# A change to a kernel

A Trainium2 kernel in Tile for eight cores. Each change is traced through the code before it is run; then its result is given, and at the end why.

## The inputs

From the reference program:

~~~python
D_MODEL = 1024
BATCH = 1
SEQ = 256
DEPTH = 1
DEC_BATCH = 1
DEC_SEQ = 512
PAST_LEN = 128
D_REC = 512
N_REC_HEADS = 8
REC_HEAD = D_REC // N_REC_HEADS
CONV_W = 4
CONV_LEFT = 2
LRU_C = 8.0
D_SGU = 512
N_SGU_HEADS = 8
SGU_HEAD = D_SGU // N_SGU_HEADS
CHUNK = 128
D_MIX = D_REC + D_SGU
D_IN = 2 * D_REC + 2 * D_SGU
N_GROUPS = 4
N_EXP_PER_GROUP = 4
N_EXPERTS = N_GROUPS * N_EXP_PER_GROUP
TOP_K = 2
D_EXPERT = 512
D_PLE = 256
EPS = 1e-6
kernel_name = "hymba_style_rglru_sgu_hiermoe_encoder"
~~~

The reference program's inputs, by name, type and shape, before any split over the cores:

~~~text
x_prompt: bfloat16 [1, 256, 1024]
x_sample: bfloat16 [1, 512, 1024]
p_prompt: bfloat16 [1, 1, 256, 256]
p_sample: bfloat16 [1, 1, 512, 256]
g_mix: bfloat16 [1, 1024]
w_in: bfloat16 [1, 1024, 2048]
conv_w: bfloat16 [1, 4, 512]
conv_b: bfloat16 [1, 512]
lru_w_a: bfloat16 [1, 2, 8, 64, 64]
lru_b_a: bfloat16 [1, 2, 512]
lru_w_x: bfloat16 [1, 2, 8, 64, 64]
lru_b_x: bfloat16 [1, 2, 512]
lru_lambda: bfloat16 [1, 2, 512]
sgu_ln_g: bfloat16 [1, 512]
sgu_ln_b: bfloat16 [1, 512]
sgu_w_s: bfloat16 [1, 8, 128, 128]
sgu_b_s: bfloat16 [1, 8, 128]
g_rec_out: bfloat16 [1, 512]
g_sgu_out: bfloat16 [1, 512]
w_out: bfloat16 [1, 1024, 1024]
g_ffn: bfloat16 [1, 1024]
w_router_group: bfloat16 [1, 1024, 4]
b_router_group: bfloat16 [1, 4]
w_router_expert: bfloat16 [1, 1024, 16]
b_router_expert: bfloat16 [1, 16]
w_exp_gate: bfloat16 [1, 16, 1024, 512]
w_exp_up: bfloat16 [1, 16, 1024, 512]
w_exp_down: bfloat16 [1, 16, 512, 1024]
g_ple: bfloat16 [1, 1024]
w_ple_gate: bfloat16 [1, 1024, 1024]
w_ple_proj: bfloat16 [1, 256, 1024]
g_final: bfloat16 [1024]
~~~

## The kernel

This version passes the check below. Lines that stand in the diff are not repeated here, as marked.

~~~python
import concourse.bass as bass
import concourse.tile as tile
from concourse import mybir
from concourse.masks import make_identity
F32 = mybir.dt.float32
BF = mybir.dt.bfloat16
ALU = mybir.AluOpType
AF = mybir.ActivationFunctionType
AX = mybir.AxisListType
GROUPS = [list(range(8))]
EPS = 1e-6
W = 28
HW = W // 2
NS = 8 * W
def input_shard_spec():
    c8 = ("core_a", "core_b", "hbm")
    return {
        "p_prompt": (None, None, c8, None),
        "p_sample": (None, None, c8, None),
        "conv_w": (None, None, c8),
        "conv_b": (None, c8),
        "lru_w_a": (None, None, c8, None, None),
        "lru_b_a": (None, None, c8),
        "lru_w_x": (None, None, c8, None, None),
        "lru_b_x": (None, None, c8),
        "lru_lambda": (None, None, c8),
        "sgu_ln_g": (None, c8),
        "sgu_ln_b": (None, c8),
        "sgu_w_s": (None, c8, None, None),
        "sgu_b_s": (None, c8, None),
# ... lines 31 to 48 stand in the diff
        tc.add_manual_dep(later.ins, earlier.ins.name,
                          mybir.DependencyInfo(mybir.DependencyClass.Sync, mybir.DependencyReason.DATA))
# ... lines 51 to 104 stand in the diff
        for hf in range(2):
            nc.sync.dma_start(wout[s_ * 64:s_ * 64 + 64, hf * 4:hf * 4 + 4], wo_v[s_][:, hf * 4:hf * 4 + 4])
# ... lines 107 to 128 stand in the diff
    wproj = T("wproj", [128, 2, 1024], BF)
    wple = T("wple", [128, 8, 1024], BF)
    def load_expert(dst, src, e, parts=2, after=None):
        v = ins[src][0, bass.ds(pid * 2 + e, 1)].rearrange("o (k p) n -> p (o k) n", p=128)
        n = v.shape[1] // parts
        for i in range(parts):
# ... lines 135 to 236 stand in the diff
        cc.wait_inc(cc.sems[0], 16, acquire=[st_all[:]])
    seqs = ((0, 256, 2), (256, 512, 260))
    xc = T("xc", [128, 768], BF)
    tr = T("tr", [128, 768])
    ti = T("ti", [128, 768])
    av = T("av", [128, 768])
# ... lines 243 to 285 stand in the diff
    nc.vector.tensor_tensor(var[:], sts[:, 6:12], var[:], ALU.subtract)
# ... lines 287 to 305 stand in the diff
        cc.wait_inc(cc.sems[0], 16, acquire=[mg[:]])
    gcf = T("gcf", [128, 8])
    nc.vector.tensor_copy(gcf[:], gcat[:])
    for r in range(8):
# ... lines 310 to 317 stand in the diff
        nc.tensor.matmul(pss[:], msq[:, r, :], bind[:], start=r == 0, stop=r == 7)
    sm = T("sm", [96, 2])
    nc.vector.tensor_scalar(sm[:], pss[:], 1.0 / 512, EPS, ALU.mult, ALU.add)
    s2 = T("s2", [96, 2])
    nc.gpsimd.tensor_tensor(s2[:], sm[:], mhalf[0:96, 0:2], ALU.pow)
    h = T("h", [96, 1024])
# ... lines 324 to 344 stand in the diff
        nc.vector.tensor_scalar(m[:], m[:], 1.0 / 1024, EPS, ALU.mult, ALU.add)
        r = T("r" + nm, [96, 1])
        nc.gpsimd.tensor_tensor(r[:], m[:], mhalf[0:96, 0:1], ALU.pow)
        return r
    r1 = rms(sq1, "f")
    pl = ps([96, 20])
    for k in range(8):
        nc.tensor.matmul(pl[:], hgT[:, k, :], wr[:, k, :], start=k == 0, stop=k == 7)
    lg = T("lg", [96, 20])
    nc.vector.scalar_tensor_tensor(lg[:], pl[:], r1[:], br[:], ALU.mult, ALU.add)
    gm = T("gm", [96, 2])
    nc.vector.tensor_reduce(gm[:, 0:1], lg[:, 0:4], AX.X, ALU.max)
    pen = T("pen", [96, 4])
    nc.vector.tensor_scalar(pen[:], lg[:, 0:4], gm[:, 0:1], -1e30, ALU.is_lt, ALU.mult)
    le = T("le", [96, 16])
    nc.vector.tensor_tensor(le[:].rearrange("p (g e) -> p g e", g=4), lg[:, 4:20].rearrange("p (g e) -> p g e", g=4),
                            pen[:].unsqueeze(2).to_broadcast([96, 4, 4]), ALU.add)
    m8 = T("m8", [96, 8])
    nc.vector.max(m8[:], le[:])
    mask = T("mask", [96, 16], BF)
    nc.vector.tensor_scalar(mask[:], le[:], m8[:, 1:2], None, ALU.is_ge)
    ppos = ps([96, 16])
    nc.tensor.matmul(ppos[:], utri[:], mask[:], start=True, stop=True)
    posm = T("posm", [96, 8, 2], BF)
    nc.vector.scalar_tensor_tensor(posm[:].rearrange("p d e -> p (d e)"), ppos[:], 1.0, mask[:], ALU.add, ALU.mult)
    t = T("t", [96, 1024], BF)
    nc.scalar.mul(t[:], hg[:], r1[:])
    P = T("P", [96, 2, 8, W], BF)
    for e in range(2):
        nc.vector.tensor_tensor(P[:, e], iota1[:].unsqueeze(1).to_broadcast([96, 8, W]),
                                posm[:, :, e:e + 1].to_broadcast([96, 8, W]), ALU.is_equal)
    xr = []
    for e in range(2):
        xs = T("xs%d" % e, [128, 8, 8, W], BF)
        for kk in range(4):
            pg = ps([128, 2, 8, W])
            for k in range(2):
                nc.tensor.matmul(pg[:, k].rearrange("p d w -> p (d w)"), t[:, (2 * kk + k) * 128:(2 * kk + k + 1) * 128],
                                 P[:, e].rearrange("p d w -> p (d w)"), start=True, stop=True)
            ev = nc.vector.tensor_copy if kk % 2 else nc.scalar.copy
            ev(xs[:, :, 2 * kk:2 * kk + 2, :].rearrange("p d k w -> p k d w"), pg[:])
        xe = T("xr%d" % e, [128, 8, 8, W], BF)
        with tc.collective(replica_groups=GROUPS, shared_outs=[xe[:]], sems=1) as cc:
            cc.remote_dma_broadcast_einops(xe[:].rearrange("p r k w -> p r (k w)"), xs[:].rearrange("p r k w -> p r (k w)"),
                                           remote_sem=cc.sems[0], rearrange="R P S F -> S P R F")
            cc.wait_inc(cc.sems[0], 16, acquire=[xe[:]])
        xr.append(xe)
    nc.vector.tensor_scalar(gm[:, 1:2], gm[:, 0:1], -1.0, None, ALU.mult)
    nm1 = T("nm1", [96, 1])
    nc.vector.tensor_scalar(nm1[:], m8[:, 0:1], -1.0, None, ALU.mult)
    ge = T("ge", [96, 4])
    gs = T("gs", [96, 1])
    nc.scalar.activation(ge[:], lg[:, 0:4], AF.Exp, bias=gm[:, 1:2], accum_out=gs[:])
    ex = T("ex", [96, 16])
    nc.scalar.activation(ex[:], le[:], AF.Exp, bias=nm1[:])
    sx = T("sx", [96, 16])
    es = T("es", [96, 1])
    nc.vector.scalar_tensor_tensor(sx[:], le[:], m8[:, 1:2], ex[:], ALU.is_ge, ALU.mult, accum_out=es[:])
    den = T("den", [96, 1])
    nc.vector.tensor_tensor(den[:], es[:], gs[:], ALU.mult)
    nc.vector.reciprocal(den[:], den[:])
    gate = T("gate", [96, 8, 2], BF)
    nc.vector.tensor_scalar(gate[:].rearrange("p r e -> p (r e)"), sx[:], den[:], None, ALU.mult)
    Pg = T("Pg", [96, 2, 2, 8, HW], BF)
    PTg = T("PTg", [8 * HW, 4, 96], BF)
    ptg = ps([8 * HW, 4, 96], BF)
    for e in range(2):
        for a in range(2):
            nc.vector.tensor_tensor(Pg[:, e, a], P[:, e, :, a * HW:(a + 1) * HW], gate[:, :, e:e + 1].to_broadcast([96, 8, HW]), ALU.mult)
            nc.tensor.transpose(ptg[:, 2 * e + a, :], Pg[:, e, a].rearrange("p d b -> p (d b)"), ident[0:96, 0:96])
    nc.vector.tensor_copy(PTg[:], ptg[:])
    pT = T("pT", [128, 2, 96], BF)
    ppt = ps([128, 2, 96], BF)
    for k in range(2):
        nc.tensor.transpose(ppt[:, k, :], p_sb[:, k * 128:(k + 1) * 128], ident[0:96, 0:96])
    nc.scalar.copy(pT[:], ppt[:])
    proj = T("proj", [96, 1024])
    for n in range(2):
        pj = ps([96, 512])
        for k in range(2):
            nc.tensor.matmul(pj[:], pT[:, k, :], wproj[:, k, n * 512:(n + 1) * 512], start=k == 0, stop=k == 1)
        nc.scalar.mul(proj[:, n * 512:(n + 1) * 512], pj[:], 0.5)
    sgs = st.enter_context(tc.sbuf_pool(name="sgs", bufs=3))
    hT = T("hT", [128, 2, 4, NS], BF)
    z = []
    for e in range(2):
        xv = xr[e][:].rearrange("p r k (a b) -> p k a r b", a=2)
        for m in range(4):
            pgu = ps([128, 2, NS])
            ms_ = slice(m * 128, (m + 1) * 128)
            for j, w in enumerate((w1, w3)):
                for k in range(8):
# ... lines 437 to 442 stand in the diff
                dep(nc.sync.dma_start(gple[:], ins["g_ple"][0:1, :].to_broadcast([96, 1024])), mm)
                dep(nc.sync.dma_start(gfin[:], ins["g_final"].rearrange("(o n) -> o n", o=1).to_broadcast([96, 1024])), mm)
            sg = sgs.tile([128, NS], BF, name="sg")
            nc.scalar.activation(sg[:], pgu[:, 0, :], AF.Silu)
            nc.vector.tensor_tensor(hT[:, e, m, :], sg[:], pgu[:, 1, :], ALU.mult)
        y = T("y%d" % e, [8 * HW, 2, 1024], BF)
        for a in range(2):
            for n in range(2):
                py = ps([8 * HW, 512])
                for m in range(4):
                    nc.tensor.matmul(py[:], hT[:, e, m, a * 8 * HW:(a + 1) * 8 * HW], w2[:, e, m, n * 512:(n + 1) * 512],
                                     start=m == 0, stop=m == 3)
                ev = nc.vector.tensor_copy if n else nc.scalar.copy
                ev(y[:, a, n * 512:(n + 1) * 512], py[:])
        ze = T("z%d" % e, [8 * HW, 2, 1024], BF)
        with tc.collective(replica_groups=GROUPS, shared_outs=[ze[:]], sems=1) as cc:
            cc.remote_dma_broadcast_einops(ze[:].rearrange("p a f -> p (a f)"), y[:].rearrange("p a f -> p (a f)"),
                                           remote_sem=cc.sems[0], rearrange="R (S w) f -> S (R w) f")
            cc.wait_inc(cc.sems[0], 16, acquire=[ze[:]])
        z.append(ze)
    h2 = T("h2", [96, 1024])
    t2 = T("t2", [96, 1024], BF)
    t2T = T("t2T", [128, 8, 96], BF)
    sq2 = T("sq2", [96, 2])
    pc0 = [ps([96, 512]) for n in range(2)]
    for e in range(2):
        for n in range(2):
            ns = slice(n * 512, (n + 1) * 512)
            for a in range(2):
                nc.tensor.matmul(pc0[n][:], PTg[:, 2 * e + a, :], z[e][:, a, ns], start=(e == 0 and a == 0), stop=(e == 1 and a == 1))
    for n in range(2):
        ns = slice(n * 512, (n + 1) * 512)
        nc.vector.tensor_tensor(h2[:, ns], h[:, ns], pc0[n][:], ALU.add)
        nc.vector.tensor_tensor(t2[:, ns], h2[:, ns], gple[:, ns], ALU.mult)
        nc.scalar.activation(junkA[0:96, ns], h2[:, ns], AF.Square, accum_out=sq2[:, n:n + 1])
        pt = ps([128, 4, 96], BF)
        for k in range(4):
            nc.tensor.transpose(pt[:, k, :], t2[:, n * 512 + k * 128:n * 512 + (k + 1) * 128], ident[0:96, 0:96])
        nc.scalar.copy(t2T[:, 4 * n:4 * n + 4, :], pt[:])
    r2 = rms(sq2, "p")
    r2h = T("r2h", [96, 1])
    nc.vector.tensor_scalar(r2h[:], r2[:], 0.5, None, ALU.mult)
    th = T("th", [96, 1024])
    sq3 = T("sq3", [96, 4])
    for n in range(4):
        ns = slice(n * 256, (n + 1) * 256)
        pq = ps([96, 256])
        for k in range(8):
            nc.tensor.matmul(pq[:], t2T[:, k, :], wple[:, k, ns], start=k == 0, stop=k == 7)
        nc.scalar.activation(th[:, ns], pq[:], AF.Tanh, scale=r2h[:])
        nc.vector.scalar_tensor_tensor(th[:, ns], th[:, ns], 1.0, proj[:, ns], ALU.add, ALU.mult)
        nc.vector.tensor_tensor(h2[:, ns], h2[:, ns], th[:, ns], ALU.add)
        nc.scalar.activation(junkA[0:96, ns], h2[:, ns], AF.Square, accum_out=sq3[:, n:n + 1])
    r3 = rms(sq3, "o")
    fin = T("fin", [96, 2, 512], BF)
    fin_all = T("fin_all", [96, 2, 8, 512], BF)
    for n in range(2):
        ns = slice(n * 512, (n + 1) * 512)
        nc.vector.scalar_tensor_tensor(fin[:, n], h2[:, ns], r3[:], gfin[:, ns], ALU.mult, ALU.mult)
        with tc.collective(replica_groups=GROUPS, shared_outs=[fin_all[:, n]], sems=1) as cc:
            cc.remote_dma_broadcast_einops(fin_all[:, n], fin[:, n], remote_sem=cc.sems[0], repeat="R p f -> S p R f")
            cc.wait_inc(cc.sems[0], 16, acquire=[fin_all[:, n]])
        nc.sync.dma_start(outs[0][0].rearrange("(r p) d -> p r d", p=32)[:, :, ns], fin_all[0:32, n])
        nc.scalar.dma_start(outs[1][0].rearrange("(r p) d -> p r d", p=64)[:, :, ns], fin_all[32:96, n])
~~~

## The check

Each version is built for the chip and then run in the instruction-level simulator with its race detector on. The run must end, and the outputs must be finite and agree with the reference within bounds. A version can fail by a data race, a semaphore race, a deadlock, NaN or inf, wrong values, a read of memory that it has not written, or a refusal by the build. The simulator fills memory that was never written with NaN and refuses most reads of bytes that still belong to an earlier tile. Tile gives a tile its slot at its first write; tiles of one tag take their slots in the order in which the code first writes them, while other ready work may be reordered; a deadlock over slots is found when the kernel is built.

## Change 1, to the kernel above

~~~diff
--- before.py
+++ after.py
@@ -31,18 +31,18 @@
     }
 def kernel(tc, ins, outs):
     nc = tc.nc
-    pid = nc.partition_id()
     from contextlib import ExitStack
     with ExitStack() as st:
-        body(nc, tc, pid, ins, outs, st)
-def body(nc, tc, pid, ins, outs, st):
+        body(nc, tc, ins, outs, st)
+def body(nc, tc, ins, outs, st):
     sb = st.enter_context(tc.sbuf_pool(name="sb", bufs=1))
-    pp = st.enter_context(tc.psum_pool(name="ps", bufs=8))
+    pp = st.enter_context(tc.psum_pool(name="ps", bufs=7))
+    pq1 = st.enter_context(tc.psum_pool(name="psb", bufs=1))
     def ps(shape, dt=F32):
         return pp.tile(shape, dt, name="bank")
-    shared = {"x_sb": "A", "fin_all": "A", "xT": "B", "z0": "B", "z1": "c1b", "zz1": "c1b", "S": "c1", "zz2": "c2", "h": "c2",
+    shared = {"x_sb": "A", "fin_all": "A", "xT": "B", "z0": "B", "z1": "c1b", "zz1": "c1b", "zz2": "c2", "h": "c2",
               "tr": "c3", "hT": "c3", "ti": "c4", "y0": "c4", "av": "c5", "h2": "c5", "bv": "c6", "th": "c6",
-              "dg": "c7", "y1": "c7", "xs0": "c8", "xs1": "c6", "hg": "c9", "xr1": "c4b", "vh": "c4b", "win": "c8", "junkV": "c9", "a2": "c10", "t": "c10"}
+              "dg": "c7", "vh": "c4b", "y1": "c7", "xs0": "c8", "xs1": "c6", "hg": "c9", "xr1": "c4b", "win": "c8", "junkV": "c9", "a2": "c10", "t": "c10"}
     def T(name, shape, dt=F32):
         return sb.tile(shape, dt, name=name, tag=shared.get(name, name))
     def dep(later, earlier):
@@ -51,54 +51,62 @@
     x_sb = T("x_sb", [128, 6, 1024], BF)
     xs_v = ins["x_sample"][0].rearrange("(i p) d -> p i d", p=128)
     nc.sync.dma_start(x_sb[:, 0:2, :], ins["x_prompt"][0].rearrange("(i p) d -> p i d", p=128))
-    nc.sync.dma_start(x_sb[:, 2:4, :], xs_v[:, 0:2, :])
-    nc.sync.dma_start(x_sb[:, 4:6, :], xs_v[:, 2:4, :])
+    pid = nc.partition_id()
     win = T("win", [128, 8, 4, 64], BF)
     win_v = ins["w_in"][0].rearrange("(k p) n -> p k n", p=128)
+    for slot, q in enumerate((0, 2, 1, 3)):
+        nc.scalar.dma_start(win[:, :, slot], win_v[:, :, bass.ds(pid * 64 + q * 512, 64)])
+    nc.scalar.dma_start(x_sb[:, 2:4, :], xs_v[:, 0:2, :])
+    nc.scalar.dma_start(x_sb[:, 4:6, :], xs_v[:, 2:4, :])
     gmix = T("gmix", [128, 8], BF)
+    nc.sync.dma_start(gmix[:], ins["g_mix"][0].rearrange("(k p) -> p k", p=128), allow_slow_non_contiguous=True)
     small = T("small", [128, 3], BF)
-    nc.scalar.dma_start(gmix[:], ins["g_mix"][0].rearrange("(k p) -> p k", p=128), allow_slow_non_contiguous=True)
-    for slot, q in enumerate((0, 2, 1, 3)):
-        nc.scalar.dma_start(win[:, :, slot, :], win_v[:, :, bass.ds(pid * 64 + q * 512, 64)])
-    for j, k in enumerate(("lru_b_a", "lru_b_x", "lru_lambda")):
+    for j, k in ((2, "lru_lambda"), (0, "lru_b_a"), (1, "lru_b_x")):
         nc.sync.dma_start(small[:, j:j + 1], ins[k][0].rearrange("d (c o) -> (d c) o", o=1))
     cw = T("cw", [64, 4], BF)
     nc.sync.dma_start(cw[:], ins["conv_w"][0].rearrange("k c -> c k"), allow_slow_non_contiguous=True)
-    cb = T("cb", [128, 1], BF)
+    cb = T("cb", [128, 2], BF)
     cbv = ins["conv_b"][0].rearrange("(c o) -> c o", o=1)
-    nc.sync.dma_start(cb[0:64, :], cbv)
-    nc.sync.dma_start(cb[64:128, :], cbv)
-    wa = T("wa", [64, 2, 64], BF)
-    wx = T("wx", [64, 2, 64], BF)
-    nc.sync.dma_start(wa[:], ins["lru_w_a"][0, :, 0].rearrange("d i j -> i d j"))
-    nc.sync.dma_start(wx[:], ins["lru_w_x"][0, :, 0].rearrange("d i j -> i d j"))
+    nc.sync.dma_start(cb[0:64, 0:1], cbv)
+    nc.sync.dma_start(cb[64:128, 0:1], cbv)
+    nc.sync.dma_start(cb[64:128, 1:2], ins["sgu_ln_g"][0].rearrange("(c o) -> c o", o=1))
+    wa = T("wa", [128, 64], BF)
+    wx = T("wx", [128, 64], BF)
+    nc.sync.dma_start(wa[:], ins["lru_w_a"][0, :, 0].rearrange("d i j -> (d i) j"))
+    nc.sync.dma_start(wx[:], ins["lru_w_x"][0, :, 0].rearrange("d i j -> (d i) j"))
     ws = T("ws", [128, 128], BF)
     nc.sync.dma_start(ws[:], ins["sgu_w_s"][0, 0])
-    lng = T("lng", [128, 64], BF)
     lnb = T("lnb", [128, 64], BF)
-    nc.sync.dma_start(lng[:], ins["sgu_ln_g"][0:1, :].to_broadcast([128, 64]))
     nc.sync.dma_start(lnb[:], ins["sgu_ln_b"][0:1, :].to_broadcast([128, 64]))
     bs = T("bs", [1, 128], BF)
     nc.sync.dma_start(bs[:], ins["sgu_b_s"][0])
     ident = T("ident", [128, 128], BF)
     make_identity(nc, ident[:])
-    ones = T("ones", [128, 128], BF)
+    ones = T("ones", [128, 512], BF)
     nc.vector.memset(ones[:], 1.0)
+    onesf = T("onesf", [128, 128])
+    nc.vector.memset(onesf[:], 1.0)
     mhalf = T("mhalf", [128, 8])
     nc.vector.memset(mhalf[:], -0.5)
+    zz1 = T("zz1", [128, 776], BF)
+    nc.vector.memset(zz1[:, 0:2], 0.0)
+    nc.vector.memset(zz1[:, 258:260], 0.0)
+    nc.vector.memset(zz1[:, 772:773], 0.0)
+    bind = T("bind", [128, 2], BF)
+    nc.vector.memset(bind[:], 0.0)
+    nc.vector.memset(bind[0:64, 0:1], 1.0)
+    nc.vector.memset(bind[64:128, 1:2], 1.0)
+    def warm(n, rhs):
+        pw = ps([128, rhs.shape[-1]])
+        for i in range(n):
+            nc.tensor.matmul(pw[:], ones[0:rhs.shape[0], 0:128], rhs, start=True, stop=True)
+    warm(9, ones[:])
     utri = T("utri", [96, 96], BF)
     nc.gpsimd.memset(utri[:], 0.0)
     nc.gpsimd.affine_select(out=utri[:], in_=utri[:], compare_op=ALU.is_ge, fill=1.0, base=0,
                             pattern=[[-1, 96]], channel_multiplier=1)
     iota1 = T("iota1", [96, W], BF)
     nc.gpsimd.iota(iota1[:], [[1, W]], base=1, channel_multiplier=0, allow_small_or_imprecise_dtypes=True)
-    bind = T("bind", [128, 2], BF)
-    nc.vector.memset(bind[:], 0.0)
-    nc.vector.memset(bind[0:64, 0:1], 1.0)
-    nc.vector.memset(bind[64:128, 1:2], 1.0)
-    gmf = T("gmf", [128, 8])
-    nc.vector.tensor_copy(gmf[:], gmix[:])
-    winf = win[:].rearrange("p k q c -> p k (q c)")
     wout = T("wout", [128, 8, 1024], BF)
     wo_v = ins["w_out"][0].rearrange("(s r c) n -> s c r n", s=2, c=64)
     for s_ in range(2):
@@ -107,22 +115,13 @@
     gcat = T("gcat", [128, 8], BF)
     nc.sync.dma_start(gcat[0:64, :], ins["g_rec_out"][0].rearrange("(r c) -> c r", c=64), allow_slow_non_contiguous=True)
     nc.sync.dma_start(gcat[64:128, :], ins["g_sgu_out"][0].rearrange("(r c) -> c r", c=64), allow_slow_non_contiguous=True)
-    wr = T("wr", [128, 8, 20], BF)
-    nc.sync.dma_start(wr[:, :, 0:4], ins["w_router_group"][0].rearrange("(k p) e -> p k e", p=128), allow_slow_non_contiguous=True)
-    nc.sync.dma_start(wr[:, :, 4:20], ins["w_router_expert"][0].rearrange("(k p) e -> p k e", p=128), allow_slow_non_contiguous=True)
-    br = T("br", [96, 20], BF)
-    nc.sync.dma_start(br[:, 0:4], ins["b_router_group"][0:1, :].to_broadcast([96, 4]))
-    nc.sync.dma_start(br[:, 4:20], ins["b_router_expert"][0:1, :].to_broadcast([96, 16]))
     xown = T("xown", [96, 1024], BF)
-    nc.sync.dma_start(xown[0:32, :], ins["x_prompt"][0, bass.ds(pid * 32, 32), :])
-    nc.sync.dma_start(xown[32:96, :], ins["x_sample"][0, bass.ds(pid * 64, 64), :])
     p_sb = T("p_sb", [96, 256], BF)
-    nc.sync.dma_start(p_sb[0:32, :], ins["p_prompt"][0, 0])
-    nc.sync.dma_start(p_sb[32:96, :], ins["p_sample"][0, 0])
     gffn = T("gffn", [96, 1024], BF)
     gple = T("gple", [96, 1024], BF)
     gfin = T("gfin", [96, 1024], BF)
-    nc.sync.dma_start(gffn[:], ins["g_ffn"][0:1, :].to_broadcast([96, 1024]))
+    wr = T("wr", [128, 8, 20], BF)
+    br = T("br", [96, 20], BF)
     w1 = T("w1", [128, 2, 8, 512], BF)
     w3 = T("w3", [128, 2, 8, 512], BF)
     w2 = T("w2", [128, 2, 4, 1024], BF)
@@ -135,102 +134,96 @@
             d = nc.sync.dma_start(dst[:, e, i * n:i * n + n], v[:, i * n:i * n + n])
             if after is not None:
                 dep(d, after)
-    load_expert(w1, "w_exp_gate", 0)
-    load_expert(w3, "w_exp_up", 0)
-    halfi = T("halfi", [128, 64], BF)
-    nc.vector.tensor_scalar(halfi[0:64, :], ident[0:64, 0:64], 0.5, None, ALU.mult)
-    nc.vector.tensor_scalar(halfi[64:128, :], ident[64:128, 64:128], 0.5, None, ALU.mult)
-    cwf = T("cwf", [64, 4])
-    nc.vector.tensor_copy(cwf[:], cw[:])
-    cbf = T("cbf", [128, 1])
-    nc.vector.tensor_copy(cbf[:], cb[:])
-    dcw = T("dcw", [64, 4, 128], BF)
-    for k in range(4):
-        for hh in range(2):
-            nc.vector.tensor_scalar(dcw[:, k, hh * 64:hh * 64 + 64], ident[0:64, 0:64], cwf[:, k:k + 1], None, ALU.mult)
-    hb = T("hb", [128, 2])
-    nc.vector.tensor_scalar(hb[:], small[:, 0:2], 0.5, None, ALU.mult)
-    spm = T("spm", [128, 2])
+    spm = T("spm", [128, 1])
     spe = T("spe", [128, 3])
     nc.scalar.activation(spe[:, 0:1], small[:, 2:3], AF.Abs)
     nc.scalar.activation(spe[:, 1:2], spe[:, 0:1], AF.Exp, scale=-1.0)
     nc.scalar.activation(spe[:, 2:3], spe[:, 1:2], AF.Ln, bias=1.0)
-    spr = T("spr", [128, 1])
-    nc.vector.tensor_scalar(spr[:], small[:, 2:3], -1.0, 0.0, ALU.mult, ALU.max)
-    nc.vector.tensor_tensor(spr[:], spr[:], spe[:, 2:3], ALU.add)
-    nc.vector.tensor_scalar(spm[:, 0:1], spr[:], -4.0, None, ALU.mult)
-    nc.vector.tensor_scalar(spm[:, 1:2], spr[:], -8.0, None, ALU.mult)
-    for k in range(8):
-        nc.vector.tensor_scalar(winf[:, k], winf[:, k], gmf[:, k:k + 1], None, ALU.mult)
-    wsT = T("wsT", [128, 128], BF)
-    pst = ps([128, 128], BF)
-    nc.tensor.transpose(pst[:], ws[:], ident[:])
-    nc.scalar.copy(wsT[:], pst[:])
+    for slot in range(4):
+        nc.vector.tensor_tensor(win[:, :, slot], win[:, :, slot], gmix[:].unsqueeze(2).to_broadcast([128, 8, 64]), ALU.mult)
     xT = T("xT", [128, 8, 768], BF)
     ssq = T("ssq", [128, 6])
+    rs = T("rs", [128, 6])
     junkA = T("junkA", [128, 1024], BF)
     junkV = T("junkV", [128, 1024], BF)
-    for i in range(6):
-        pt = ps([128, 8, 128], BF)
+    dg = T("dg", [128, 6, 128])
+    zz2 = T("zz2", [128, 768])
+    g2 = T("g2", [128, 768], BF)
+    gsq = T("gsq", [128, 768], BF)
+    u = T("u", [128, 768], BF)
+    vt = T("vt", [128, 6, 64], BF)
+    stt = T("stt", [128, 12])
+    pst = pq1.tile([128, 512], F32, name="pstat")
+    off = (2, 260, 516)
+    for j in range(3):
+        cs = slice(j * 256, (j + 1) * 256)
+        for i in (2 * j, 2 * j + 1):
+            pt = ps([128, 8, 128], BF)
+            for k in range(8):
+                nc.tensor.transpose(pt[:, k, :], x_sb[:, i, k * 128:(k + 1) * 128], ident[:])
+            nc.vector.tensor_copy(xT[:, :, i * 128:(i + 1) * 128], pt[:])
+            if i == 5:
+                nc.vector.tensor_tensor_reduce(junkV[:], x_sb[:, i, :], x_sb[:, i, :], 1.0, 0.0, ALU.mult, ALU.add, ssq[:, i:i + 1])
+            else:
+                nc.scalar.activation(junkA[:], x_sb[:, i, :], AF.Square, accum_out=ssq[:, i:i + 1])
+        js = slice(2 * j, 2 * j + 2)
+        nc.vector.tensor_scalar(ssq[:, js], ssq[:, js], 1.0 / 1024, EPS, ALU.mult, ALU.add)
+        nc.gpsimd.tensor_tensor(rs[:, js], ssq[:, js], mhalf[:, 0:2], ALU.pow)
+        p1 = ps([128, 256])
         for k in range(8):
-            nc.tensor.transpose(pt[:, k, :], x_sb[:, i, k * 128:(k + 1) * 128], ident[:])
-        if i % 2 == 0:
-            nc.vector.tensor_copy(xT[:, :, i * 128:(i + 1) * 128], pt[:])
-            nc.scalar.activation(junkA[:], x_sb[:, i, :], AF.Square, accum_out=ssq[:, i:i + 1])
-        else:
-            nc.scalar.copy(xT[:, :, i * 128:(i + 1) * 128], pt[:])
-            nc.vector.tensor_tensor_reduce(junkV[:], x_sb[:, i, :], x_sb[:, i, :], 1.0, 0.0, ALU.mult, ALU.add, ssq[:, i:i + 1])
-    rs = T("rs", [128, 6])
-    nc.vector.tensor_scalar(ssq[:], ssq[:], 1.0 / 1024, EPS, ALU.mult, ALU.add)
-    nc.gpsimd.tensor_tensor(rs[:], ssq[:], mhalf[:, 0:6], ALU.pow)
-    rsh = T("rsh", [128, 6], BF)
-    nc.vector.tensor_copy(rsh[:], rs[:])
-    rshf = T("rshf", [128, 6])
-    nc.vector.tensor_copy(rshf[:], rsh[:])
-    rsl = T("rsl", [128, 6])
-    nc.vector.tensor_tensor(rsl[:], rs[:], rshf[:], ALU.subtract)
-    dg = T("dg", [128, 6, 2, 128], BF)
-    S = T("S", [128, 768])
-    for i in range(6):
-        nc.vector.tensor_scalar(dg[:, i, 0, :], ident[:], rshf[:, i:i + 1], None, ALU.mult)
-        nc.vector.tensor_scalar(dg[:, i, 1, :], ident[:], rsl[:, i:i + 1], None, ALU.mult)
-    for j in range(3):
-        pS = ps([128, 256])
+            nc.tensor.matmul(p1[:], win[:, k, 0:2, :].rearrange("p q c -> p (q c)"), xT[:, k, cs], start=k == 0, stop=k == 7)
+        p2 = ps([128, 256])
+        for k in range(8):
+            nc.tensor.matmul(p2[:], win[:, k, 2:4, :].rearrange("p q c -> p (q c)"), xT[:, k, cs], start=k == 0, stop=k == 7)
+        S = ps([128, 256])
         for ii in range(2):
             i = 2 * j + ii
-            nc.tensor.matmul(pS[:, ii * 128:(ii + 1) * 128], ones[:], dg[:, i, 0, :], start=True, stop=False)
-            nc.tensor.matmul(pS[:, ii * 128:(ii + 1) * 128], ones[:], dg[:, i, 1, :], start=False, stop=True)
-        nc.scalar.copy(S[:, j * 256:(j + 1) * 256], pS[:])
-    zz1 = T("zz1", [128, 776], BF)
-    nc.vector.memset(zz1[:, 0:2], 0.0)
-    nc.vector.memset(zz1[:, 258:260], 0.0)
-    nc.vector.memset(zz1[:, 772:773], 0.0)
-    zz2 = T("zz2", [128, 768])
-    off = (2, 260, 516)
-    for j in range(3):
-        p2 = ps([128, 256])
-        for k in range(8):
-            nc.tensor.matmul(p2[:], winf[:, k, 128:256], xT[:, k, j * 256:(j + 1) * 256], start=k == 0, stop=k == 7)
-        nc.vector.tensor_tensor(zz2[:, j * 256:(j + 1) * 256], p2[:], S[:, j * 256:(j + 1) * 256], ALU.mult)
-        p1 = ps([128, 256])
-        for k in range(8):
-            nc.tensor.matmul(p1[:], winf[:, k, 0:128], xT[:, k, j * 256:(j + 1) * 256], start=k == 0, stop=k == 7)
-        nc.vector.tensor_tensor(zz1[:, off[j]:off[j] + 256], p1[:], S[:, j * 256:(j + 1) * 256], ALU.mult)
-    g2 = T("g2", [128, 768], BF)
-    nc.scalar.activation(g2[:], zz2[:], AF.Gelu_apprx_tanh)
-    u = T("u", [128, 768], BF)
-    nc.scalar.activation(u[64:128, 0:256], zz1[64:128, 2:258], AF.Gelu_apprx_tanh)
-    nc.scalar.activation(u[64:128, 256:768], zz1[64:128, 260:772], AF.Gelu_apprx_tanh)
-    vt = T("vt", [128, 6, 64], BF)
-    pv = ps([128, 6, 64], BF)
-    for i in range(6):
-        nc.tensor.transpose(pv[:, i, :], g2[64:128, i * 128:(i + 1) * 128], ident[64:128, 64:128])
-    nc.vector.tensor_copy(vt[:], pv[:])
-    stt = T("stt", [128, 12])
-    nc.vector.tensor_reduce(stt[:, 0:6], vt[:], AX.X, ALU.add)
-    vsq = T("vsq", [128, 6, 64])
-    nc.vector.tensor_tensor(vsq[:], vt[:], vt[:], ALU.mult)
-    nc.vector.tensor_reduce(stt[:, 6:12], vsq[:], AX.X, ALU.add)
+            nc.vector.tensor_scalar(dg[:, i, :], ident[:], rs[:, i:i + 1], None, ALU.mult)
+            nc.tensor.matmul(S[:, ii * 128:(ii + 1) * 128], onesf[:], dg[:, i, :], start=True, stop=True)
+        Ss = T("Ss%d" % (j % 2), [128, 256])
+        nc.scalar.copy(Ss[:], S[:])
+        nc.vector.tensor_tensor(zz2[:, cs], p2[:], Ss[:], ALU.mult)
+        nc.vector.tensor_tensor(zz1[:, off[j]:off[j] + 256], p1[:], Ss[:], ALU.mult)
+        nc.scalar.activation(g2[:, cs], zz2[:, cs], AF.Gelu_apprx_tanh)
+        nc.scalar.activation(u[64:128, cs], zz1[64:128, off[j]:off[j] + 256], AF.Gelu_apprx_tanh)
+        pv = ps([128, 2, 64], BF)
+        for ii in range(2):
+            ts = slice((2 * j + ii) * 128, (2 * j + ii + 1) * 128)
+            nc.tensor.transpose(pv[:, ii, :], g2[64:128, ts], ident[64:128, 64:128])
+        nc.vector.tensor_copy(vt[:, js, :], pv[:])
+        nc.gpsimd.tensor_tensor(gsq[64:128, cs], g2[64:128, cs], g2[64:128, cs], ALU.mult)
+        for ii in range(2):
+            i = 2 * j + ii
+            ts = slice(i * 128, (i + 1) * 128)
+            nc.tensor.matmul(pst[:, i:i + 1], g2[64:128, ts], ones[64:128, 0:1], start=True, stop=True)
+            nc.tensor.matmul(pst[:, 6 + i:7 + i], gsq[64:128, ts], ones[64:128, 0:1], start=True, stop=True)
+        if j == 0:
+            cwf = T("cwf", [64, 4])
+            nc.vector.tensor_copy(cwf[:], cw[:])
+            cbf = T("cbf", [128, 2])
+            nc.vector.tensor_copy(cbf[:], cb[:])
+            dcw = T("dcw", [64, 4, 2, 64], BF)
+            for k in range(4):
+                nc.vector.tensor_scalar(dcw[:, k], ident[0:64, 0:64].unsqueeze(1).to_broadcast([64, 2, 64]), cwf[:, k:k + 1], None, ALU.mult)
+            halfi = T("halfi", [128, 64], BF)
+            nc.vector.tensor_scalar(halfi[0:64, :], ident[0:64, 0:64], 0.5, None, ALU.mult)
+            nc.vector.tensor_scalar(halfi[64:128, :], ident[64:128, 64:128], 0.5, None, ALU.mult)
+            hb = T("hb", [128, 2])
+            nc.vector.tensor_scalar(hb[:], small[:, 0:2], 0.5, None, ALU.mult)
+            spr = T("spr", [128, 1])
+            nc.vector.tensor_scalar(spr[:], small[:, 2:3], -1.0, 0.0, ALU.mult, ALU.max)
+            nc.vector.tensor_tensor(spr[:], spr[:], spe[:, 2:3], ALU.add)
+            nc.vector.tensor_scalar(spm[:], spr[:], -4.0, None, ALU.mult)
+            wsT = T("wsT", [128, 128], BF)
+            pws = ps([128, 128], BF)
+            nc.tensor.transpose(pws[:], ws[:], ident[:])
+            nc.vector.tensor_copy(wsT[:], pws[:])
+            B2 = T("B2", [128, 128])
+            pB = ps([128, 128])
+            nc.tensor.matmul(pB[64:128, :], lnb[:], wsT[:], start=True, stop=False)
+            nc.tensor.matmul(pB[64:128, :], ones[0:1, 0:64], bs[:], start=False, stop=True)
+            nc.vector.tensor_copy(B2[64:128, :], pB[64:128, :])
+    nc.vector.tensor_copy(stt[:], pst[:, 0:12])
     st_all = T("st_all", [128, 8, 12])
     with tc.collective(replica_groups=GROUPS, shared_outs=[st_all[:]], sems=1) as cc:
         cc.remote_dma_broadcast_einops(st_all[:], stt[:], remote_sem=cc.sems[0], repeat="R p f -> S p R f")
@@ -243,43 +236,53 @@
     a2 = T("a2", [128, 768])
     bv = T("bv", [128, 768])
     hh_ = T("hh_", [128, 768], BF)
+    def rev(t0, n):
+        return slice(t0 + n - 1, t0 - 1 if t0 else None, -1)
     for (t0, n, o) in seqs:
+        s = slice(t0, t0 + n)
         pc = ps([128, n])
         for k in range(4):
-            nc.tensor.matmul(pc[:], dcw[:, k, :], zz1[0:64, o - 2 + k:o - 2 + k + n], start=k == 0, stop=k == 3)
-        nc.vector.tensor_scalar(xc[:, t0:t0 + n], pc[:], cbf[:], None, ALU.add)
-    for (t0, n, o) in seqs:
+            nc.tensor.matmul(pc[:], dcw[:, k].rearrange("p a c -> p (a c)"), zz1[0:64, o - 2 + k:o - 2 + k + n], start=k == 0, stop=k == 3)
+        nc.scalar.activation(xc[0:64, s], pc[0:64, :], AF.Identity, bias=cbf[0:64, 0:1])
+        nc.vector.tensor_scalar(xc[64:128, rev(t0, n)], pc[64:128, :], cbf[64:128, 0:1], None, ALU.add)
         pr = ps([128, n])
-        nc.tensor.matmul(pr[:], wa[:].rearrange("i d j -> i (d j)"), xc[0:64, t0:t0 + n], start=True, stop=True)
-        nc.scalar.activation(tr[:, t0:t0 + n], pr[:], AF.Tanh, bias=hb[:, 0:1], scale=0.5)
         pi = ps([128, n])
-        nc.tensor.matmul(pi[:], wx[:].rearrange("i d j -> i (d j)"), xc[0:64, t0:t0 + n], start=True, stop=True)
-        nc.scalar.activation(ti[:, t0:t0 + n], pi[:], AF.Tanh, bias=hb[:, 1:2], scale=0.5)
-    for (t0, n, o) in seqs:
-        s = slice(t0, t0 + n)
-        nc.scalar.activation(a2[:, s], tr[:, s], AF.Exp, bias=spm[:, 1:2], scale=spm[:, 1:2])
-        nc.scalar.activation(av[:, s], tr[:, s], AF.Exp, bias=spm[:, 0:1], scale=spm[:, 0:1])
-        nc.vector.tensor_scalar(a2[:, s], a2[:, s], 1.0, None, ALU.min)
+        for (dst, w) in ((pr, wa), (pi, wx)):
+            nc.tensor.matmul(dst[0:64, :], w[0:64, :], xc[0:64, s], start=True, stop=True)
+            nc.tensor.matmul(dst[64:128, :], w[64:128, :], xc[64:128, s], start=True, stop=True)
+        nc.scalar.activation(tr[:, s], pr[:], AF.Tanh, bias=hb[:, 0:1], scale=0.5)
+        nc.scalar.activation(av[:, s], tr[:, s], AF.Exp, bias=spm[:], scale=spm[:])
+        nc.scalar.activation(ti[:, s], pi[:], AF.Tanh, bias=hb[:, 1:2], scale=0.5)
+        nc.vector.scalar_tensor_tensor(a2[:, s], av[:, s], 1.0, av[:, s], ALU.min, ALU.mult)
         nc.vector.scalar_tensor_tensor(bv[:, s], ti[:, s], 1.0, xc[:, s], ALU.add, ALU.mult)
-    for (t0, n, o) in seqs:
-        s = slice(t0, t0 + n)
-        nc.scalar.activation(a2[:, s], a2[:, s], AF.Sqrt, bias=1.0, scale=-1.0)
-        nc.vector.tensor_tensor(bv[:, s], bv[:, s], a2[:, s], ALU.mult)
-        nc.vector.tensor_tensor_scan(hh_[0:64, s], av[0:64, s], bv[0:64, s], 0.0, ALU.mult, ALU.add)
-        rv = slice(t0 + n - 1, t0 - 1 if t0 else None, -1)
-        nc.vector.tensor_tensor_scan(hh_[64:128, rv], av[64:128, rv], bv[64:128, rv], 0.0, ALU.mult, ALU.add)
+    warm(4, xc[:, 256:768])
     yT = T("yT", [128, 8, 96], BF)
     ysl = (yT[:, :, 0:32], yT[:, :, 32:96])
     def own(ap, n):
         return ap.rearrange("c (s f) -> c s f", s=8)
     for q, (t0, n, o) in enumerate(seqs):
+        s = slice(t0, t0 + n)
+        nc.vector.tensor_scalar(a2[:, s], a2[:, s], 1.0, None, ALU.min)
+        nc.scalar.activation(a2[:, s], a2[:, s], AF.Sqrt, bias=1.0, scale=-1.0)
+        nc.vector.tensor_tensor(bv[:, s], bv[:, s], a2[:, s], ALU.mult)
+        nc.vector.tensor_tensor_scan(hh_[:, s], av[:, s], bv[:, s], 0.0, ALU.mult, ALU.add)
         ph = ps([64, n])
-        nc.tensor.matmul(ph[:], halfi[:], hh_[:, t0:t0 + n], start=True, stop=True)
-        nc.vector.tensor_tensor(ysl[q][0:64], own(ph[:], n), own(g2[0:64, t0:t0 + n], n), ALU.mult)
+        nc.tensor.matmul(ph[:], halfi[0:64, :], hh_[0:64, s], start=True, stop=False)
+        nc.tensor.matmul(ph[:], halfi[64:128, :], hh_[64:128, rev(t0, n)], start=False, stop=True)
+        nc.vector.tensor_tensor(ysl[q][0:64], own(ph[:], n), own(g2[0:64, s], n), ALU.mult)
     sts = T("sts", [128, 12])
     got_stats = nc.vector.tensor_reduce(sts[:], st_all[:].rearrange("p r s -> p s r"), AX.X, ALU.add)
-    load_expert(w1, "w_exp_gate", 1, after=got_stats)
-    load_expert(w3, "w_exp_up", 1, after=got_stats)
+    late = [(xown[0:32, :], ins["x_prompt"][0, bass.ds(pid * 32, 32), :]),
+            (xown[32:96, :], ins["x_sample"][0, bass.ds(pid * 64, 64), :]),
+            (gffn[:], ins["g_ffn"][0:1, :].to_broadcast([96, 1024])),
+            (wr[:, :, 0:4], ins["w_router_group"][0].rearrange("(k p) e -> p k e", p=128)),
+            (wr[:, :, 4:20], ins["w_router_expert"][0].rearrange("(k p) e -> p k e", p=128)),
+            (br[:, 0:4], ins["b_router_group"][0:1, :].to_broadcast([96, 4])),
+            (br[:, 4:20], ins["b_router_expert"][0:1, :].to_broadcast([96, 16])),
+            (p_sb[0:32, :], ins["p_prompt"][0, 0]), (p_sb[32:96, :], ins["p_sample"][0, 0])]
+    for (d_, s_) in late:
+        dep(nc.sync.dma_start(d_, s_, allow_slow_non_contiguous=True), got_stats)
+    load_expert(w1, "w_exp_gate", 0, after=got_stats)
     nc.vector.tensor_scalar(sts[:], sts[:], 1.0 / 512, None, ALU.mult)
     var = T("var", [128, 6])
     nc.vector.tensor_tensor(var[:], sts[:, 0:6], sts[:, 0:6], ALU.mult)
@@ -287,19 +290,20 @@
     nc.vector.tensor_scalar(var[:], var[:], 0.0, EPS, ALU.max, ALU.add)
     rstd = T("rstd", [128, 6])
     nc.gpsimd.tensor_tensor(rstd[:], var[:], mhalf[:, 0:6], ALU.pow)
-    vh = T("vh", [128, 6, 64])
-    vn = T("vn", [128, 6, 64], BF)
+    vh = T("vh", [128, 6, 64], BF)
     for i in range(6):
         nc.vector.tensor_scalar(vh[:, i, :], vt[:, i, :], sts[:, i:i + 1], rstd[:, i:i + 1], ALU.subtract, ALU.mult)
-    nc.gpsimd.tensor_tensor(vh[:], vh[:], lng[:].unsqueeze(1).to_broadcast([128, 6, 64]), ALU.mult)
-    nc.gpsimd.tensor_tensor(vn[:], vh[:], lnb[:].unsqueeze(1).to_broadcast([128, 6, 64]), ALU.add)
+    sgt = T("sgt", [128, 768], BF)
     for q, (t0, n, o) in enumerate(seqs):
+        s = slice(t0, t0 + n)
         pm = ps([128, n])
         for i in range(n // 128):
-            o_ = pm[64:128, i * 128:(i + 1) * 128]
-            nc.tensor.matmul(o_, ones[0:1, 0:64], bs[:], start=True, stop=False)
-            nc.tensor.matmul(o_, vn[:, t0 // 128 + i, :], wsT[:], start=False, stop=True)
-        nc.vector.tensor_tensor(ysl[q][64:128], own(pm[64:128, :], n), own(u[64:128, t0:t0 + n], n), ALU.mult)
+            nc.tensor.matmul(pm[64:128, i * 128:(i + 1) * 128], vh[:, t0 // 128 + i, :], wsT[:], start=True, stop=True)
+        nc.vector.scalar_tensor_tensor(sgt[64:128, s].rearrange("c (i t) -> c i t", t=128),
+                                       pm[64:128, :].rearrange("c (i t) -> c i t", t=128), cbf[64:128, 1:2],
+                                       B2[64:128, :].unsqueeze(1).to_broadcast([64, n // 128, 128]), ALU.mult, ALU.add)
+        nc.vector.tensor_tensor(ysl[q][64:128], own(sgt[64:128, s], n), own(u[64:128, s], n), ALU.mult)
+    warm(6, yT[:].rearrange("p s f -> p (s f)")[:, 0:512])
     mg = T("mg", [128, 8, 96], BF)
     with tc.collective(replica_groups=GROUPS, shared_outs=[mg[:]], sems=1) as cc:
         cc.remote_dma_broadcast_einops(mg[:], yT[:], remote_sem=cc.sems[0], rearrange="R P S F -> S P R F")
@@ -310,8 +314,9 @@
         nc.vector.tensor_scalar(wout[:, r], wout[:, r], gcf[:, r:r + 1], None, ALU.mult)
     msq = T("msq", [128, 8, 96], BF)
     got_mg = nc.vector.tensor_tensor(msq[:], mg[:], mg[:], ALU.mult)
-    for e in range(2):
-        load_expert(w2, "w_exp_down", e, after=got_mg)
+    load_expert(w3, "w_exp_up", 0, after=got_mg)
+    load_expert(w1, "w_exp_gate", 1, after=got_mg)
+    load_expert(w3, "w_exp_up", 1, after=got_mg)
     dep(nc.sync.dma_start(wproj[:], ins["w_ple_proj"][0].rearrange("(k p) n -> p k n", p=128)), got_mg)
     pss = ps([96, 2])
     for r in range(8):
@@ -324,21 +329,31 @@
     hg = T("hg", [96, 1024], BF)
     hgT = T("hgT", [128, 8, 96], BF)
     sq1 = T("sq1", [96, 4])
-    for n in range(4):
+    pab = [[ps([96, 512]) for i in range(2)] for j in range(2)]
+    def wout_mm(n):
         ns = slice(n * 256, (n + 1) * 256)
-        pa = ps([96, 256])
-        pb = ps([96, 256])
+        bs_ = slice((n % 2) * 256, (n % 2 + 1) * 256)
+        pa, pb = pab[n // 2]
         for r in range(8):
-            nc.tensor.matmul(pa[:], mg[0:64, r, :], wout[0:64, r, ns], start=r == 0, stop=r == 7)
-            nc.tensor.matmul(pb[:], mg[64:128, r, :], wout[64:128, r, ns], start=r == 0, stop=r == 7)
-        nc.vector.scalar_tensor_tensor(h[:, ns], pa[:], s2[:, 0:1], xown[:, ns], ALU.mult, ALU.add)
-        nc.vector.scalar_tensor_tensor(h[:, ns], pb[:], s2[:, 1:2], h[:, ns], ALU.mult, ALU.add)
+            nc.tensor.matmul(pa[:, bs_], mg[0:64, r, :], wout[0:64, r, ns], start=r == 0, stop=r == 7)
+            nc.tensor.matmul(pb[:, bs_], mg[64:128, r, :], wout[64:128, r, ns], start=r == 0, stop=r == 7)
+        nc.vector.scalar_tensor_tensor(h[:, ns], pa[:, bs_], s2[:, 0:1], xown[:, ns], ALU.mult, ALU.add)
+        nc.vector.scalar_tensor_tensor(h[:, ns], pb[:, bs_], s2[:, 1:2], h[:, ns], ALU.mult, ALU.add)
         nc.vector.tensor_tensor(hg[:, ns], h[:, ns], gffn[:, ns], ALU.mult)
         nc.scalar.activation(junkA[0:96, ns], h[:, ns], AF.Square, accum_out=sq1[:, n:n + 1])
+    def hg_tr(n):
         pt = ps([128, 2, 96], BF)
         for k in range(2):
             nc.tensor.transpose(pt[:, k, :], hg[:, n * 256 + k * 128:n * 256 + (k + 1) * 128], ident[0:96, 0:96])
         nc.scalar.copy(hgT[:, 2 * n:2 * n + 2, :], pt[:])
+    wout_mm(0)
+    wout_mm(1)
+    wout_mm(2)
+    hg_tr(0)
+    wout_mm(3)
+    hg_tr(1)
+    hg_tr(2)
+    hg_tr(3)
     def rms(sq, nm):
         m = T("m" + nm, [96, 1])
         nc.vector.tensor_reduce(m[:], sq[:], AX.X, ALU.add)
@@ -437,6 +452,8 @@
                     mm = nc.tensor.matmul(pgu[:, j, :].rearrange("p (a r b) -> p a r b", a=2, r=8), w[:, e, k, ms_], xv[:, k],
                                           start=k == 0, stop=k == 7)
             if e == 0 and m == 0:
+                for e_ in range(2):
+                    load_expert(w2, "w_exp_down", e_, after=mm)
                 for hf in range(4):
                     dep(nc.sync.dma_start(wple[:, 2 * hf:2 * hf + 2],
                                           ins["w_ple_gate"][0].rearrange("(k p) n -> p k n", p=128)[:, 2 * hf:2 * hf + 2]), mm)
~~~

### Trace

1. The hunks in order.
 - Head: `pid` moves into `body`; pool "ps" drops to 7 banks and "psb" takes 1; `S` leaves tag c1, while `vh` stays on c4b.
 - Loads: `win` and part of `x_sb` go on the scalar queue; `cb` becomes [128, 2]; `wa`/`wx` become [128, 64]; `lng` goes; `ones` widens to 512; `onesf`, early `zz1` memsets and `warm` are added; router, `xown`, `p_sb`, `gffn` and expert loads move later.
 - Front loop: one pass j = 0..2 with `rs`, fp32 `dg`, PSUM `S`, `Ss0`/`Ss1`, `gsq`, `pst`; at j == 0 also `cwf`, `cbf`, `dcw`, `halfi`, `hb`, `spm`, `wsT`, `B2`.
 - Recurrence: the second half of `xc` is stored reversed; one 128-partition scan; `ph` gets two accumulating matmuls.
 - `late` DMAs behind `got_stats`; SGU uses bf16 `vh`, `sgt`, `B2`.
 - Expert loads hang on `got_mg` or `mm`; `wout_mm` uses four `pab` banks.

2. Banks. 7 + 1 = 8 two-KiB banks, the full PSUM. In a front trip `pt`, `pt`, `p1`, `p2`, `S`, `pv` take six rotating slots, and j = 0 adds `pws` and `pB`. Does the eighth tile wait for ever? It takes the slot of the first `pt`, whose only reader is `nc.vector.tensor_copy(xT[...], pt[:])`, which depends on nothing later. Four `pab` tiles leave three slots for `hg_tr`, each freed by a scalar copy. No cycle.

3. `pst` columns. Trip j = 0 writes columns 0, 1, 6, 7; j = 1 writes 2, 3, 8, 9; j = 2 writes 4, 5, 10, 11. Then `stt` reads `pst[:, 0:12]`, all written. Each matmul is its own start/stop group, so a later `first_mm` clears bits and keeps data, as the Trainium skill's PSUM page states. All of them contract over partitions 64 to 127, one row tile.

4. Norm factors. `rs[:, js]` has two columns per trip, from `ssq[:, js]`, written for both i. `dg` is fp32 and `onesf` is fp32, so the operand types agree. `S` is copied to SBUF first, so each product has a single PSUM input. `Ss0` is reused at j = 2 after the readers of j = 0. This holds.

5. `cb`, the widened tile. The writes are:
 `nc.sync.dma_start(cb[0:64, 0:1], cbv)`
 `nc.sync.dma_start(cb[64:128, 0:1], cbv)`
 `nc.sync.dma_start(cb[64:128, 1:2], ins["sgu_ln_g"]...)`
 They cover column 0 on all 128 partitions and column 1 on partitions 64 to 127. Who writes column 1 on partitions 0 to 63? No printed line does; there is no memset of `cb`, and its tag is its own name, so no earlier tile of that tag supplied bytes. The reader is `nc.vector.tensor_copy(cbf[:], cb[:])`, which spans [128, 2]. It reads 64 bf16 elements that nothing has written.

6. Could omitted lines write them? `cb` is created and loaded inside fully printed hunks, and the copy stands in the j == 0 branch, also printed. The later uses `cbf[0:64, 0:1]`, `cbf[64:128, 0:1]` and `cbf[64:128, 1:2]` avoid the hole, so no output value depends on it. The copy itself still reads it on every schedule, and the check names a read of unwritten memory as a failure. The bytes are NaN, so `cbf[0:64, 1]` would also hold NaN, but the cause is the unwritten read.

7. Other partly written tiles. `B2` is written on 64:128 and read on 64:128. `gsq` is written and read on 64:128. `sgt` likewise. `zz1` gets zeros at columns 0 to 1, 258 to 259 and 772, and data at 2..257, 260..515 and 516..771; the conv for the second sequence reads from 258 with k up to 3, so 258..772. All covered. `small` receives all three columns. `cb` alone has a hole.

8. Recurrence order. For (0, 256), `rev` gives `slice(255, None, -1)`; for (256, 512) it gives `slice(767, 255, -1)`. `xc[64:128]` is thus time-reversed within its sequence, `wa[64:128]` holds direction 1 through "(d i) j", and the forward scan over all partitions runs direction 1 backwards in time. `hh_[64:128, rev(t0, n)]` restores order in the moving operand. Values agree with the old form; `a2` is min(a, 1)·a, then clipped at 1.

9. `ph`. The two matmuls are
 `nc.tensor.matmul(ph[:], halfi[0:64, :], hh_[0:64, s], start=True, stop=False)` and
 `nc.tensor.matmul(ph[:], halfi[64:128, :], hh_[64:128, rev(t0, n)], start=False, stop=True)`.
 They have K = 64 at start partitions 0 and 64, so they are row tiles 0 and 64 of one mode, and both write partitions 0 to 63 of one bank. Is queue order enough? The skill's PSUM page reports that two TensorE writes from different row tiles of one tiling mode into one bank × quadrant raise the collision error, or give silently wrong sums at one or two columns. Here there are 256 or 512 columns. Nothing printed orders the pair beyond the queue. This is a second fault on the chip; whether the simulator models it is not shown. `pr` and `pi` also use both row tiles in one bank, but on different quadrants.

10. SGU. `pB` accumulates lnbᵀ·wsT plus the bias; `scalar_tensor_tensor` applies the gain `cbf[64:128, 1:2]` to `pm` and adds `B2`. Only `pm` is in PSUM. Distributing the gain and offset through the chunk matmul is exact algebra.

11. Late loads. `xown`, `gffn`, `wr`, `br` and `p_sb` are written under the same names before their first readers in code order. The w2 loads follow `mm` at e = 0, m = 0, and the first `w2` reader comes after the four m trips. No DMA waits on an instruction that needs that DMA.

12. `wout_mm`. Trips n = 0 and 1 share `pab[0]`, columns 0 to 255 and 256 to 511. The n = 1 start comes after the n = 0 group is complete, so no open group loses its bits. `pa` and `pb` stay in separate banks for row tiles 0 and 64.

13. Weighing. The read of `cb[0:64, 1:2]` by the full-tile copy to `cbf` is certain, lies in the first front trip, and precedes the `ph` pair through `dcw`, `xc` and the scan. The row-tile collision in `ph` ranks second. A NaN report on that copy would be the same event under another label. The forecast is a stop at the `cbf` copy for reading memory never written.

Verdict before the run: it reads memory that it has not written, or goes out of bounds (chance of passing: 6 in 100).

### Result

The version read memory that it had not written, or went out of bounds.

~~~text
concourse.bass_interp.WorkerFailure: Worker process crashed during simulation: 1 (exit code 1), 2 (exit code 1), 3 (exit code 1), 4 (exit code 1), 5 (exit code 1), 6 (exit code 1), 7 (exit code 1), 8 (exit code 1)
Worker 1 raised RuntimeError: Attempt to read data for sbuf tensor cb_127 (id: 11) accessed memory that's partially uninitialized
(The other workers' errors are in this exception's `raised`, and on stderr.)
~~~

## Trying a fix

Step 5 found this fault. The sbuf tensor `cb_127` in worker 1's message is `cb`, and the "partially uninitialized" bytes are `cb[0:64, 1:2]`, read by the [128, 2] copy to `cbf`. The copy needs to take only the two loaded regions.

~~~diff
--- before.py
+++ after.py
@@ -202,5 +202,6 @@
             nc.vector.tensor_copy(cwf[:], cw[:])
             cbf = T("cbf", [128, 2])
-            nc.vector.tensor_copy(cbf[:], cb[:])
+            nc.vector.tensor_copy(cbf[:, 0:1], cb[:, 0:1])
+            nc.vector.tensor_copy(cbf[64:128, 1:2], cb[64:128, 1:2])
             dcw = T("dcw", [64, 4, 2, 64], BF)
             for k in range(4):
~~~

Both copies read only bytes that the three loads write, and every reader of `cbf` uses column 0 or partitions 64 to 127 of column 1. The patch adds one Vector copy and no space. The remaining risk is a fault that the early stop hid, chiefly the pair of matmuls into `ph` from row tiles 0 and 64; the other partly written tiles are read only where written, so a pass is likelier. Chance of passing: 80 in 100.

The patched version failed with a data race.

~~~text
concourse.bass_interp.WorkerRaceCondition: Worker process crashed during simulation: 1 (exit code 1), 2 (exit code 1), 3 (exit code 1), 4 (exit code 1), 5 (exit code 1), 6 (exit code 1), 7 (exit code 1), 8 (exit code 1)
Worker 1 raised bass_rust.PsumBankConflict: PSUM bank conflict (core 0): PE WRITE(bank_493) and the earlier PE WRITE(bank_493) both use PSUM bank 0, partitions 0-31, and nothing orders them: the earlier instruction is PE instruction #300 and engine PE is only synchronized with PE instructions through #282. PSUM collision: two Tensor Engine matmuls from different row tiles (stationary operands at SBUF partitions 0 and 64, tiling mode 64x64) write the same PSUM bank quadrant (partitions 0-63 and 0-63) without ordering. The PE array runs different row tiles of one tiling mode concurrently; on trn [cut]
[cut]
~~~

### A second try, on top of the first

The `cb` read is gone, so the run reaches the fault it hid, the one step 13 ranked second. PE wrote `bank_493` (PSUM bank 0) twice, the earlier write being PE #300, while PE is synchronized only through #282. The quoted row tiles, partitions 0 and 64 in mode 64x64, both writing 0-63, fit only the `ph` pair: `halfi[0:64, :]` and `halfi[64:128, :]`, each K = 64, M = 64. `pr` and `pi` put their row tiles on different output halves; `pa` and `pb` use separate banks. The message is cut after "on trn". The repair must give both matmuls one row tile. Zero-padding `halfi` to K = 128 twice does so and keeps the single scan and the reversed moving operand, which a split scan would lose.

~~~diff
--- before.py
+++ after.py
@@ -207,7 +207,8 @@
             for k in range(4):
                 nc.vector.tensor_scalar(dcw[:, k], ident[0:64, 0:64].unsqueeze(1).to_broadcast([64, 2, 64]), cwf[:, k:k + 1], None, ALU.mult)
-            halfi = T("halfi", [128, 64], BF)
-            nc.vector.tensor_scalar(halfi[0:64, :], ident[0:64, 0:64], 0.5, None, ALU.mult)
-            nc.vector.tensor_scalar(halfi[64:128, :], ident[64:128, 64:128], 0.5, None, ALU.mult)
+            halfi = T("halfi", [128, 2, 64], BF)
+            nc.vector.memset(halfi[:], 0.0)
+            nc.vector.tensor_scalar(halfi[0:64, 0, :], ident[0:64, 0:64], 0.5, None, ALU.mult)
+            nc.vector.tensor_scalar(halfi[64:128, 1, :], ident[64:128, 64:128], 0.5, None, ALU.mult)
             hb = T("hb", [128, 2])
             nc.vector.tensor_scalar(hb[:], small[:, 0:2], 0.5, None, ALU.mult)
@@ -269,6 +270,6 @@
         nc.vector.tensor_tensor_scan(hh_[:, s], av[:, s], bv[:, s], 0.0, ALU.mult, ALU.add)
         ph = ps([64, n])
-        nc.tensor.matmul(ph[:], halfi[0:64, :], hh_[0:64, s], start=True, stop=False)
-        nc.tensor.matmul(ph[:], halfi[64:128, :], hh_[64:128, rev(t0, n)], start=False, stop=True)
+        nc.tensor.matmul(ph[:], halfi[:, 0, :], hh_[:, s], start=True, stop=False)
+        nc.tensor.matmul(ph[:], halfi[:, 1, :], hh_[:, rev(t0, n)], start=False, stop=True)
         nc.vector.tensor_tensor(ysl[q][0:64], own(ph[:], n), own(g2[0:64, s], n), ALU.mult)
     sts = T("sts", [128, 12])
~~~

Both matmuls contract over all 128 partitions, so they share one row tile and queue order is enough. The scan writes every row of `hh_` over both sequences, and the zero blocks multiply finite values, so the sums are unchanged. `halfi` grows by 128 bytes per partition, which should fit. The main risk is a further fault later in the code, in the moved loads or the `pab` banks, though the trace finds none there. Chance of passing: 84 in 100.

The patched version passed the check.

The last run confirms that both reported faults are gone and that nothing later fails; no chip ran the patched version. The `halfi` patch cures the row-tile fault: both matmuls into `ph` now use one row tile, and no wait is added. One row tile is not the only cure, although the second try says that the repair must give it: two PSUM banks, or a wait between the two writes, would also meet the rule. The patch spends half of each contraction on zeros and adds a memset. The single scan and the reversed moving operand stay. No other printed place needs mending.

## Why change 1 failed

Two rules decide the case. From the check: reading memory that the version never wrote is a failure. From the Trainium skill's PSUM page: matmuls from different row tiles of one tiling mode must not write one bank and quadrant unordered, and queue order does not suffice.

Before the change `cb` was [128, 1], fully loaded by two DMAs, and one matmul over all 128 partitions of `halfi` and `hh_` wrote `ph`.

On a chip only the checker objects to this read: the stale values would reach `cbf[0:64, 1:2]`, and every printed use of `cbf` takes `cbf[0:64, 0:1]`, `cbf[64:128, 0:1]` or `cbf[64:128, 1:2]` (not run).

The trace in hindsight. The forecast was right. Step 5 decided it by listing the three writes against the full copy; step 6 confirmed that everything needed is printed. Two details are false. Step 1 has the expert loads hang on `got_mg` or `mm`, but `load_expert(w1, "w_exp_gate", 0, after=got_stats)` hangs on `got_stats`. Step 13 puts `dcw` on the path from the `cbf` copy to `ph`, but `dcw` reads `cwf`; the path runs through `xc`, `bv` and the scan. Neither bears on the verdict. Step 9's second fault is borne out: once the read was mended, the next run stopped at the `ph` pair, which also settles that the simulator models this collision. Step 13 ranked the two faults in the order in which they showed. Step 2's absence of a slot cycle is borne out, since the program was built and ran to its end. Steps 10, 11 and 12, and step 8 apart from the moving operand of `ph`, which now spans all 128 partitions, concern lines that the repair keeps, and the patched version passed in simulation.

To carry over. When a tile gains a column that is loaded on only some partitions, list its writers by partition and column and compare them with each whole-tile `[:]` read, even where every later use avoids the hole. When one matmul is split by input partitions, check that the parts do not write one PSUM bank and quadrant from different row tiles of one tiling mode with only queue order between them.
